# A change to a kernel

A Trainium2 kernel in Tile. Each change is traced through the code before it is run; then its result is given, and at the end why.

## The inputs

From the reference program:

~~~python
D_MODEL = 2048
BATCH = 1
SEQ = 512
DEPTH = 2
N_MIXERS = 2
N_FOX_LAYERS = (DEPTH + 1) // 2
N_RET_LAYERS = DEPTH // 2
FOX_HEAD_DIM = 128
FOX_HEADS = D_MODEL // FOX_HEAD_DIM
FOX_WIDTH = FOX_HEADS * FOX_HEAD_DIM
FOX_BLOCK = 128
FOX_IN_COLS = 4 * FOX_WIDTH + FOX_HEADS
RET_QK_DIM = 256
RET_HEADS = D_MODEL // RET_QK_DIM
RET_V_DIM = 2 * RET_QK_DIM
RET_QK_WIDTH = RET_HEADS * RET_QK_DIM
RET_V_WIDTH = RET_HEADS * RET_V_DIM
RET_CHUNK = 128
RET_IN_COLS = 2 * RET_QK_WIDTH + 2 * RET_V_WIDTH
ROPE_BASE = 10000.0
LN_EPS = 1e-5
GN_EPS = 1e-6
QK_EPS = 1e-6
DEEPNORM_ALPHA = (2.0 * DEPTH) ** 0.25
DEEPNORM_BETA = (8.0 * DEPTH) ** -0.25
kernel_name = "fox_retnet_interleaved_deepnorm"
_drawn_inputs = setup_inputs
def setup_inputs(seed: int = 0) -> dict:
    key = jax.random.key(seed)
    ks = jax.random.split(key, 10)
    std_in = D_MODEL ** -0.5
    fox_col_scale = jnp.ones((FOX_IN_COLS,), jnp.float32).at[2 * FOX_WIDTH:3 * FOX_WIDTH].set(DEEPNORM_BETA)
    ret_col_scale = jnp.ones((RET_IN_COLS,), jnp.float32).at[
        2 * RET_QK_WIDTH:2 * RET_QK_WIDTH + RET_V_WIDTH].set(DEEPNORM_BETA)
    x = jax.random.normal(ks[0], (BATCH, SEQ, D_MODEL), jnp.float32)
    fox_w_in = jax.random.normal(ks[1], (N_FOX_LAYERS, D_MODEL, FOX_IN_COLS), jnp.float32) * std_in * fox_col_scale
    fox_b_f = 3.0 + 0.5 * jax.random.normal(ks[2], (N_FOX_LAYERS, FOX_HEADS), jnp.float32)
    fox_q_gain = 1.0 + 0.02 * jax.random.normal(ks[3], (N_FOX_LAYERS, FOX_HEAD_DIM), jnp.float32)
    fox_k_gain = 1.0 + 0.02 * jax.random.normal(ks[4], (N_FOX_LAYERS, FOX_HEAD_DIM), jnp.float32)
    fox_w_out = (jax.random.normal(ks[5], (N_FOX_LAYERS, FOX_WIDTH, D_MODEL), jnp.float32)
                 * (FOX_WIDTH ** -0.5) * DEEPNORM_BETA)
    ret_w_in = jax.random.normal(ks[6], (N_RET_LAYERS, D_MODEL, RET_IN_COLS), jnp.float32) * std_in * ret_col_scale
    ret_w_out = (jax.random.normal(ks[7], (N_RET_LAYERS, RET_V_WIDTH, D_MODEL), jnp.float32)
                 * (RET_V_WIDTH ** -0.5) * DEEPNORM_BETA)
    ln_gain = 1.0 + 0.02 * jax.random.normal(ks[8], (DEPTH, D_MODEL), jnp.float32)
    ln_bias = 0.02 * jax.random.normal(ks[9], (DEPTH, D_MODEL), jnp.float32)
    return {"x": x, "fox_w_in": fox_w_in, "fox_b_f": fox_b_f, "fox_q_gain": fox_q_gain,
            "fox_k_gain": fox_k_gain, "fox_w_out": fox_w_out, "ret_w_in": ret_w_in,
            "ret_w_out": ret_w_out, "ln_gain": ln_gain, "ln_bias": ln_bias}
def setup_inputs(seed=0):
    import zlib
    import numpy as np
    out = dict(_drawn_inputs(seed))
    spreads = {}
    factors = {'fox_b_f': 55.256, 'fox_q_gain': 31.324, 'fox_k_gain': 87.062}
    for name, (base, spread) in spreads.items():
        noise = np.random.default_rng([zlib.crc32(name.encode()), seed]).standard_normal(out[name].shape)
        drawn = base * np.exp(spread * noise) if base else spread * noise
        out[name] = __import__('jax').numpy.asarray(drawn.astype(out[name].dtype))
    for name, factor in factors.items():
        out[name] = (out[name] * factor).astype(out[name].dtype)
    return out
~~~

## The kernel

This version passes the check below.

~~~python
from collections import deque
from contextlib import ExitStack
from functools import partial
import numpy as np
import concourse.bass as bass
import concourse.tile as tile
from concourse import mybir
from concourse.masks import make_identity, make_causal_mask
from concourse._compat import with_exitstack
F32 = mybir.dt.float32
F32R = mybir.dt.float32r
I32 = mybir.dt.int32
AF = mybir.ActivationFunctionType
ALU = mybir.AluOpType
AX = mybir.AxisListType
P = 128
D = 2048
S = 512
KT = D // P
ST = S // P
FH = 16
RH = 8
LN_EPS = 1e-5
GN_EPS = 1e-6
QK_EPS = 1e-6
ALPHA = 4.0 ** 0.25
FOX_SCALE = P ** -0.5
NEG = -1e30
@with_exitstack
def trunk(ctx: ExitStack, tc: tile.TileContext, xT, x, fw_in, fb_f, columns, fw_out, rw_in, rw_out,
          ln_g, ln_b, rot, decay, out):
    nc = tc.nc
    pool = ctx.enter_context(tc.tile_pool(name="sb", bufs=1))
    psum = ctx.enter_context(tc.tile_pool(name="ps", bufs=1, space=bass.MemoryType.PSUM))
    dram = ctx.enter_context(tc.tile_pool(name="dr", bufs=1, space=bass.MemoryType.DRAM))
    def f32(t):
        return t.bitcast(F32)
    def sb8(name, dt=F32, bufs=1, tag=None):
        return pool.tile([P, 4, 512], dt, name=name, tag=tag or name, bufs=bufs)
    def sb2(name, dt=F32, bufs=2, tag=None):
        return pool.tile([P, 512], dt, name=name, tag=tag or name, bufs=bufs)
    def acc():
        return psum.tile([P, 512], F32, name="acc", tag="acc", bufs=5)
    def mmp():
        return psum.tile([P, 512], F32, name="mmp", tag="mmp", bufs=3)
    def trp():
        return mmp().rearrange("p (a b) -> p a b", a=4)
    ident = pool.tile([P, P], F32, name="ident")
    make_identity(nc, ident)
    causal = pool.tile([P, P], F32, name="causal")
    make_causal_mask(nc, causal, NEG)
    cols = pool.tile([P, 2 + 2 * KT], F32, name="cols")
    gq, gk = cols[:, 0:1], cols[:, 1:2]
    bf = pool.tile([FH, 1], F32, name="bf")
    pending = deque()
    def tick():
        if pending:
            piece = pending.popleft()
            if piece is not None:
                piece()
    def finish_pending():
        while pending:
            tick()
    def rsqrt(dst, src, n, scale, eps):
        v = pool.tile([P, n], F32, name="rsq_v", tag=f"rsq_v{n}", bufs=2)
        t = pool.tile([P, n], F32, name="rsq_t", tag=f"rsq_t{n}", bufs=2)
        nc.vector.tensor_scalar(v, src, scale, eps, op0=ALU.mult, op1=ALU.add)
        nc.vector.tensor_scalar(t.bitcast(I32), v.bitcast(I32), 1, None, op0=ALU.logical_shift_right)
        nc.vector.tensor_scalar(dst.bitcast(I32), t.bitcast(I32), -1.0, float(0x5F3759DF),
                                op0=ALU.mult, op1=ALU.add)
        for _ in range(3):
            nc.vector.tensor_mul(t, dst, dst)
            nc.vector.tensor_mul(t, t, v)
            nc.vector.tensor_scalar(t, t, -0.5, 1.5, op0=ALU.mult, op1=ALU.add)
            nc.vector.tensor_mul(dst, dst, t)
    def split(src, h, l):
        nc.scalar.activation(h, src, AF.Copy)
        nc.vector.tensor_sub(l, src, f32(h))
    def weights(parts, h=None, l=None):
        raw = pool.tile([P, 512], F32, name="w_raw", tag="w_raw", bufs=4)
        n = 0
        for w in parts:
            m = w.shape[1]
            nc.sync.dma_start(raw[:, n:n + m], w)
            n += m
        if h is None:
            h = pool.tile([P, 512], F32R, name="w_h", tag="w_h", bufs=3)
            l = pool.tile([P, 512], F32R, name="w_l", tag="w_l", bufs=3)
        split(raw, h, l)
        return h, l
    def mm3(ps, a, b, start, stop):
        nc.tensor.matmul(ps, a[0], b[0], start=start, stop=False)
        nc.tensor.matmul(ps, a[0], b[1], start=False, stop=False)
        nc.tensor.matmul(ps, a[1], b[0], start=False, stop=stop)
    def activations():
        return [pool.tile([P, KT, S], F32R, name=f"act_{i}", tag=f"act_{i}") for i in "hl"]
    act = activations()
    def load_x(k):
        raw = sb2("x_raw", tag="nat", bufs=4)
        nc.sync.dma_start(raw, xT[k * P:(k + 1) * P, :])
        split(raw, act[0][:, k], act[1][:, k])
        if k == 3:
            nc.sync.dma_start(cols, columns)
            nc.sync.dma_start(bf, fb_f.rearrange("a h -> h a"))
    def project_rows(src, cols, before=None, blocks=range(ST)):
        ps = [acc() for _ in blocks]
        for k in range(KT):
            if before is not None:
                before(k)
            w = weights([src[k * P:(k + 1) * P, c] for c in cols])
            for p, s in zip(ps, blocks):
                mm3(p, [t[:, k, s * P:(s + 1) * P] for t in act], w, k == 0, k == KT - 1)
            tick()
        return ps
    def project_cols(src, cols):
        ps = [acc() for _ in range(4)]
        for k in range(KT):
            w = weights([src[k * P:(k + 1) * P, c] for c in cols])
            for e in range(4):
                mm3(ps[e], [t[:, e * P:(e + 1) * P] for t in w], [t[:, k] for t in act], k == 0, k == KT - 1)
            tick()
        return ps
    z = pool.tile([P, ST, D], F32, name="z")
    def add_to_z(s, c, ps, first=False):
        zs = z[:, s, c * 512:(c + 1) * 512]
        if first:
            nc.vector.scalar_tensor_tensor(zs, zs, ALPHA, ps, op0=ALU.mult, op1=ALU.add)
        else:
            nc.vector.tensor_add(zs, zs, ps)
    def project_out(y, src, rows, first=False):
        n = y[0].shape[1]
        for c in range(4):
            ps = [acc() for _ in range(ST)]
            for k in range(n):
                w = weights([src[rows + k * P:rows + (k + 1) * P, c * 512:(c + 1) * 512]])
                for s in range(ST):
                    mm3(ps[s], [t[:, k, s * P:(s + 1) * P] for t in y], w, k == 0, k == n - 1)
                tick()
            for s in range(ST):
                add_to_z(s, c, ps[s], first)
    def project_out_last(y, src, rows, hold, finish):
        n = y[0].shape[1]
        for k in range(n):
            for c in range(4):
                weights([src[rows + k * P:rows + (k + 1) * P, c * 512:(c + 1) * 512]],
                        hold[k][0][:, c], hold[k][1][:, c])
        for s in range(ST):
            st = pool.tile([P, 4, 6], F32, name="ln_st", tag="ln_st", bufs=2)
            for c in range(4):
                ps = acc()
                for k in range(n):
                    mm3(ps, [t[:, k, s * P:(s + 1) * P] for t in y], [t[:, c] for t in hold[k]],
                        k == 0, k == n - 1)
                add_to_z(s, c, ps)
                nc.vector.bn_stats(st[:, c], z[:, s, c * 512:(c + 1) * 512])
            mv = pool.tile([P, 2], F32, name="ln_mv", tag="ln_mv", bufs=2)
            nc.vector.bn_aggr(mv, st)
            r = pool.tile([P, 1], F32, name="ln_r", tag="ln_r", bufs=2)
            rsqrt(r, mv[:, 1:2], 1, 1.0, LN_EPS)
            for c in range(4):
                finish(s, c, z[:, s, c * 512:(c + 1) * 512], mv[:, 0:1], r)
    def forget():
        ps = mmp()
        wf = pool.tile([P, KT, FH], F32, name="wf", tag="w_raw", bufs=4)
        nc.sync.dma_start(wf, fw_in[:, 4 * D:].rearrange("(k p) h -> p k h", p=P))
        wfh = pool.tile([P, KT, FH], F32R, name="wfh", tag="w_h", bufs=3)
        wfl = pool.tile([P, KT, FH], F32R, name="wfl", tag="w_l", bufs=3)
        split(wf, wfh, wfl)
        for k in range(KT):
            mm3(ps[:FH], (wfh[:, k], wfl[:, k]), [t[:, k] for t in act], k == 0, k == KT - 1)
        nf = lambda n, tag: sb2("fg_" + n, bufs=2, tag=tag)[:FH]
        f, a, u, c = nf("f", "y"), nf("a", "y"), nf("u", "p"), nf("c", "p")
        nc.scalar.activation(f, ps[:FH], AF.Identity, bias=bf)
        nc.scalar.activation(a, f, AF.Abs)
        nc.scalar.activation(a, a, AF.Exp, scale=-1.0)
        nc.vector.tensor_scalar(u, a, 1.0, None, op0=ALU.add)
        nc.scalar.activation(c, u, AF.Ln)
        nc.vector.tensor_scalar(u, u, -1.0, None, op0=ALU.add)
        nc.vector.tensor_sub(a, a, u)
        nc.vector.tensor_add(c, c, a)
        nc.vector.tensor_scalar(f, f, 0.0, None, op0=ALU.min)
        nc.vector.tensor_sub(c, f, c)
        o = u
        n = 1
        while n < S:
            nc.vector.tensor_copy(o[:, :n], c[:, :n])
            nc.vector.tensor_add(o[:, n:], c[:, n:], c[:, :S - n])
            c, o = o, c
            n *= 2
        rows = dram.tile([FH, S], F32, name="c_rows")
        nc.sync.dma_start(rows, c)
        ctok = pool.tile([P, ST, FH], F32, name="c_tok")
        def turn():
            ct = trp()
            for s in range(ST):
                nc.tensor.transpose(ct[:, s, :FH], c[:, s * P:(s + 1) * P], ident[:FH, :FH])
            nc.vector.tensor_copy(ctok, ct[:, :, :FH])
        pending.append(turn)
        return rows, ctok
    def normed(ps, gain, dst):
        ss = pool.tile([P, ST, 4], F32, name="rms_ss", tag="rms_ss", bufs=2)
        raw = [sb2("nat", bufs=4) for _ in range(ST)]
        for s in range(ST):
            nc.scalar.activation(raw[s], ps[s], AF.Copy)
        for s in range(ST):
            sq = sb2("sq", tag="tmp", bufs=2)
            nc.scalar.activation(sq, raw[s], AF.Square)
            nc.vector.reduce_sum(ss[:, s], sq.rearrange("p (h d) -> p h d", h=4), axis=AX.X)
        r = pool.tile([P, ST, 4], F32, name="rms_r", tag="rms_r", bufs=2)
        rsqrt(r.rearrange("p a b -> p (a b)"), ss.rearrange("p a b -> p (a b)"), 4 * ST, 1.0 / P, QK_EPS)
        for s in range(ST):
            v = raw[s].rearrange("p (h d) -> p h d", h=4)
            nc.vector.tensor_mul(v, v, r[:, s, :, None].to_broadcast([P, 4, P]))
        def turn(s):
            t = trp()
            for h in range(4):
                nc.tensor.transpose(t[:, h], raw[s][:, h * P:(h + 1) * P], ident)
            nc.vector.tensor_scalar(dst[:, :, s * P:(s + 1) * P], t, gain, None, op0=ALU.mult)
        pending.extend([None] * 5 + [partial(turn, s) for s in range(ST)])
    def fox_scores(heads, qT, kT, rows, ctok):
        pT = [sb8("pT", bufs=2) for _ in heads]
        cb, p = {}, {}
        def rows_of(i, q):
            head = heads[i]
            if q == 0:
                cb[i] = sb2("cb")
                nc.sync.dma_start(cb[i], rows[head:head + 1, :].to_broadcast([P, S]))
            j = head % 4
            n = (q + 1) * P
            ps = mmp()
            nc.tensor.matmul(ps[:, :n], qT[:, j, q * P:(q + 1) * P], kT[:, j, :n], start=True, stop=True)
            t = sb2("t", tag="tmp", bufs=2)
            nc.scalar.activation(t[:, :n], ps[:, :n], AF.Identity, scale=FOX_SCALE,
                                 bias=ctok[:, q, head:head + 1])
            nc.vector.tensor_sub(t[:, :n], t[:, :n], cb[i][:, :n])
            nc.vector.tensor_add(t[:, n - P:n], t[:, n - P:n], causal)
            m = pool.tile([P, 4], F32, name="sm", tag="sm", bufs=4)
            nc.vector.reduce_max(m[:, 0:1], t[:, :n], axis=AX.X)
            nc.vector.tensor_scalar(m[:, 1:2], m[:, 0:1], -1.0, None, op0=ALU.mult)
            p[i, q] = sb2("p")
            nc.scalar.activation(p[i, q][:, :n], t[:, :n], AF.Exp, bias=m[:, 1:2], accum_out=m[:, 2:3])
            nc.vector.reciprocal(m[:, 3:4], m[:, 2:3])
            nc.vector.tensor_scalar(p[i, q][:, :n], p[i, q][:, :n], m[:, 3:4], 0.5, op0=ALU.mult, op1=ALU.mult)
        def turn(i, q):
            tp = trp()
            for k in range(q + 1):
                nc.tensor.transpose(tp[:, k], p[i, q][:, k * P:(k + 1) * P], ident)
            nc.scalar.activation(pT[i][:, :q + 1, q * P:(q + 1) * P], tp[:, :q + 1], AF.Copy)
        steps = [(i, q) for i in range(len(heads)) for q in range(ST)]
        def step(n):
            if n >= 2:
                turn(*steps[n - 2])
            if n < len(steps):
                rows_of(*steps[n])
        pending.extend(partial(step, n) for n in range(len(steps) + 2))
        return pT
    def twice_silu(dst, ps):
        th = sb2("th", tag="tmp", bufs=2)
        nc.scalar.activation(th, ps, AF.Tanh, scale=0.5)
        nc.vector.scalar_tensor_tensor(dst, th, 1.0, ps, op0=ALU.add, op1=ALU.mult)
    def halves(i):
        t = pool.tile([P, 2, 2, S], F32R, name=f"y{i}", tag=f"y{i}")
        return t[:, 0], t[:, 1]
    def fox_group(g, prev):
        sl = lambda i: [slice(i * D + g * 512, i * D + (g + 1) * 512)]
        ps = project_rows(fw_in, sl(1), load_x if g == 0 else None)
        finish_pending()
        kT = sb8("kT", tag="qk_a")
        normed(ps, gk, kT)
        if g == 0:
            fox_group.c = forget()
        ps = project_rows(fw_in, sl(0))
        finish_pending()
        qT = sb8("qT", tag="qk_b")
        normed(ps, gq, qT)
        if g == 0:
            nc.sync.dma_start(z, x.rearrange("(s p) d -> p s d", p=P))
        pT = fox_scores([4 * g, 4 * g + 1], qT, kT, *fox_group.c)
        v = sb8("v")
        for s, ps in enumerate(project_rows(fw_in, sl(2))):
            nc.scalar.activation(v[:, s], ps, AF.Copy)
        sg = sb8("sg")
        for j, ps in enumerate(project_cols(fw_in, sl(3))):
            twice_silu(sg[:, j], ps)
        finish_pending()
        def head_out(j, pT, y):
            ps = mmp()
            for k in range(ST):
                nc.tensor.matmul(ps[:, k * P:], v[:, k, j * P:(j + 1) * P], pT[:, k, k * P:],
                                 start=k == 0, stop=k == ST - 1)
            t = sb2("y")
            nc.vector.tensor_mul(t, ps, sg[:, j])
            split(t, y[0][:, j % 2], y[1][:, j % 2])
        y0, y1 = halves(0), halves(1)
        def second():
            pT = fox_scores([4 * g + 2, 4 * g + 3], qT, kT, *fox_group.c)
            pending.extend([partial(head_out, 2, pT[0], y1), partial(head_out, 3, pT[1], y1)])
        if prev is None:
            head_out(0, pT[0], y0)
            head_out(1, pT[1], y0)
            second()
        else:
            pending.extend([None, partial(head_out, 0, pT[0], y0), partial(head_out, 1, pT[1], y0), second])
            project_out(prev, fw_out, g * 512 - 256)
        project_out(y0, fw_out, g * 512, g == 0)
        return y1
    y = None
    for g in range(4):
        y = fox_group(g, y)
    finish_pending()
    act = activations()
    def to_columns(s, c, zs, mean, r):
        nc.vector.tensor_scalar(zs, zs, mean, r, op0=ALU.subtract, op1=ALU.mult)
        def turn():
            ps = trp()
            for i in range(4):
                nc.tensor.transpose(ps[:, i], zs[:, i * P:(i + 1) * P], ident)
            t = sb2("hT", tag="nat", bufs=4).rearrange("p (i s) -> p i s", i=4)
            for i in range(4):
                k = c * 4 + i
                nc.scalar.activation(t[:, i], ps[:, i], AF.Identity, scale=cols[:, 2 + k:3 + k],
                                     bias=cols[:, 2 + KT + k:3 + KT + k])
            sl = (slice(None), slice(c * 4, c * 4 + 4), slice(s * P, (s + 1) * P))
            nc.scalar.activation(act[0][sl], t, AF.Copy)
            nc.gpsimd.tensor_sub(act[1][sl], t, f32(act[0][sl]))
        if s < 2:
            turn()
        else:
            pending.append(turn)
    hold = [[sb8("hold", F32R, tag=t, bufs=2 if t == "pT" else 1) for t in p] for p in (("qk_a", "qk_b"), ("pT", "pT"))]
    project_out_last(y, fw_out, 14 * P, hold, to_columns)
    cos = sb2("cos", tag="p")
    nc.sync.dma_start(cos, rot[0])
    sin = sb2("sin", tag="p")
    nc.sync.dma_start(sin, rot[1])
    def rotate(dst, t1, t2):
        a, b, c, d = (sb2("rope", bufs=4, tag="nat") for _ in range(4))
        nc.vector.tensor_mul(a, t1, cos)
        nc.vector.tensor_mul(b, t2, sin)
        nc.vector.tensor_mul(c, t1, sin)
        nc.vector.tensor_mul(d, t2, cos)
        nc.vector.tensor_sub(dst[:, 0], a, b)
        nc.vector.tensor_add(dst[:, 1], c, d)
    def finish_residual():
        for c in range(4):
            cs = slice(c * 512, (c + 1) * 512)
            g, b = sb2("ln_g", tag="y"), sb2("ln_b", tag="y")
            nc.sync.dma_start(g, ln_g[0:1, cs].to_broadcast([P, 512]))
            nc.sync.dma_start(b, ln_b[0:1, cs].to_broadcast([P, 512]))
            for s in range(ST):
                zs = z[:, s, cs]
                nc.vector.tensor_mul(zs, zs, g)
                nc.vector.tensor_add(zs, zs, b)
    def ret_head(h, prev):
        last = h == RH - 1
        v = sb8("v_h", F32R, tag="v"), sb8("v_l", F32R, tag="pT", bufs=2)
        inner = sb8("inner_h", F32R, tag="pT", bufs=2), sb8("inner_l", F32R, tag="sg")
        o = sb8("o", tag="qk_a")
        mv = pool.tile([P, ST, 2], F32, name="gn_mv", tag="gn_mv", bufs=2)
        def values(blocks=range(ST)):
            c0 = 2 * D + h * 512
            ps = project_rows(rw_in, [slice(c0, c0 + 512)], blocks=blocks)
            for s, p in zip(blocks, ps):
                split(p, v[0][:, s], v[1][:, s])
        def queries_keys():
            ps = project_cols(rw_in, [slice(D + h * 256, D + (h + 1) * 256), slice(h * 256, (h + 1) * 256)])
            finish_pending()
            raw = sb8("qk_raw", tag="qk_b")
            for i in range(4):
                nc.scalar.activation(raw[:, i], ps[i], AF.Copy)
            qk = sb8("qk", tag="qk_a")
            rotate(qk[:, 0:2], raw[:, 0], raw[:, 1])
            rotate(qk[:, 2:4], raw[:, 2], raw[:, 3])
            dec = sb2("dec", tag="cb")
            nc.sync.dma_start(dec, decay[h])
            def scores(k):
                n = S - k * P
                ps = mmp()
                for i in range(2):
                    nc.tensor.matmul(ps[:, :n], qk[:, i, k * P:(k + 1) * P], qk[:, 2 + i, k * P:],
                                     start=i == 0, stop=i == 1)
                t = sb2("in", tag="y")
                nc.vector.tensor_mul(t[:, :n], ps[:, :n], dec[:, :n])
                split(t[:, :n], inner[0][:, k, k * P:], inner[1][:, k, k * P:])
            pending.extend([None] * 4 + [partial(scores, k) for k in range(ST)])
        def mix(q):
            ps = mmp()
            for k in range(q + 1):
                mm3(ps, [t[:, k, q * P:(q + 1) * P] for t in inner], [t[:, k] for t in v], k == 0, k == q)
            nc.scalar.activation(o[:, q], ps, AF.Copy)
            st = pool.tile([P, 6], F32, name="gn_st", tag="gn_st", bufs=2)
            nc.vector.bn_stats(st, o[:, q])
            nc.vector.bn_aggr(mv[:, q], st)
        def norm():
            r = pool.tile([P, ST], F32, name="gn_r", tag="gn_r", bufs=2)
            var = pool.tile([P, ST], F32, name="gn_var", tag="gn_var", bufs=2)
            nc.vector.tensor_copy(var, mv[:, :, 1])
            rsqrt(r, var, ST, 1.0, GN_EPS)
            nc.vector.tensor_scalar(r, r, 0.5, None, op0=ALU.mult)
            for q in range(ST):
                nc.vector.tensor_scalar(o[:, q], o[:, q], mv[:, q, 0:1], r[:, q:q + 1],
                                        op0=ALU.subtract, op1=ALU.mult)
        if h == 0:
            values((0, 1))
            values((2, 3))
            queries_keys()
            finish_residual()
        else:
            queries_keys()
            values()
        pending.extend([partial(mix, q) for q in range(ST)] + [norm])
        if prev is not None and not last:
            project_out(prev, rw_out, (h - 1) * 512, h == 1)
        c0 = 4 * D + h * 512
        gate = project_rows(rw_in, [slice(c0, c0 + 512)])
        finish_pending()
        y = [sb8("ry", F32R, tag="pT", bufs=2) if last else sb8("ry", F32R, tag=f"y{i}") for i in range(2)]
        for q in range(ST):
            sg = sb2("rsg", tag="nat", bufs=4)
            twice_silu(sg, gate[q])
            nc.vector.tensor_mul(o[:, q], o[:, q], sg)
        def turn(q):
            t = trp()
            for i in range(4):
                nc.tensor.transpose(t[:, i], o[:, q, i * P:(i + 1) * P], ident)
            sl = (slice(None), slice(None), slice(q * P, (q + 1) * P))
            split(t, y[0][sl], y[1][sl])
        pending.extend([None, None] + [partial(turn, q) for q in range(ST)])
        if last:
            project_out(prev, rw_out, (h - 1) * 512)
        return y
    y = None
    for h in range(RH):
        y = ret_head(h, y)
    finish_pending()
    wh, wl = activations()
    g = sb8("ln_gain", tag="sg").rearrange("p a b -> p (a b)")
    b = sb8("ln_bias", tag="v").rearrange("p a b -> p (a b)")
    nc.sync.dma_start(g, ln_g[1:2, :].to_broadcast([P, D]))
    nc.sync.dma_start(b, ln_b[1:2, :].to_broadcast([P, D]))
    def store(s, c, zs, mean, r):
        cs = slice(c * 512, (c + 1) * 512)
        nc.vector.scalar_tensor_tensor(zs, zs, mean, g[:, cs], op0=ALU.subtract, op1=ALU.mult)
        nc.vector.scalar_tensor_tensor(zs, zs, r, b[:, cs], op0=ALU.mult, op1=ALU.add)
        nc.sync.dma_start(out[s * P:(s + 1) * P, cs], zs)
    hold = [(wh[:, 4 * k:4 * k + 4], wl[:, 4 * k:4 * k + 4]) for k in range(4)]
    project_out_last(y, rw_out, (RH - 1) * 512, hold, store)
def tables():
    freq = (10000.0 ** (-np.arange(0, 256, 2) / 256.0)).astype(np.float32)
    ang = freq[:, None] * np.arange(S, dtype=np.float32)[None, :]
    rot = np.stack([np.cos(ang.astype(np.float64)), np.sin(ang.astype(np.float64))]).astype(np.float32)
    lg = np.log1p(-np.exp2(-5.0 - np.arange(RH)))
    diff = np.arange(S)[None, :] - np.arange(P)[:, None]
    dec = np.where(diff >= 0, np.exp(np.maximum(diff, 0)[None] * lg[:, None, None]), 0.0) * 256 ** -0.5
    return rot, dec.astype(np.float32)
def kernel(x, fox_w_in, fox_b_f, fox_q_gain, fox_k_gain, fox_w_out, ret_w_in, ret_w_out, ln_gain, ln_bias):
    import concourse.bacc as bacc
    from concourse.bass_utils import run_bass_kernel_spmd
    rot, dec = tables()
    columns = [np.asarray(a).reshape(-1, P).T for a in (fox_q_gain, fox_k_gain, ln_gain[0], ln_bias[0])]
    columns = np.concatenate(columns, axis=1)
    arrays = {
        "xT": np.ascontiguousarray(np.asarray(x)[0].T), "x": np.asarray(x)[0],
        "fw_in": np.asarray(fox_w_in)[0], "fb_f": fox_b_f, "columns": columns,
        "fw_out": np.asarray(fox_w_out)[0], "rw_in": np.asarray(ret_w_in)[0], "rw_out": np.asarray(ret_w_out)[0],
        "ln_g": ln_gain, "ln_b": ln_bias, "rot": rot, "decay": dec,
    }
    arrays = {k: np.ascontiguousarray(v) for k, v in arrays.items()}
    nc = bacc.Bacc("TRN2", target_bir_lowering=False, num_devices=1)
    args = [nc.dram_tensor(f"in_{k}", v.shape, F32, kind="ExternalInput").ap() for k, v in arrays.items()]
    out = nc.dram_tensor("out", (S, D), F32, kind="ExternalOutput").ap()
    with tile.TileContext(nc) as tc:
        trunk(tc, *args, out)
    r = run_bass_kernel_spmd(nc, [{f"in_{k}": v for k, v in arrays.items()}], core_ids=[0])
    return r.results[0]["out"].reshape(1, S, D)
~~~

## The check

Each version is built for the chip and then run in the instruction-level simulator with its race detector on. The run must end, and the outputs must be finite and agree with the reference within bounds. A version can fail by a data race, a semaphore race, a deadlock, NaN or inf, wrong values, a read of memory that it has not written, or a refusal by the build. The simulator fills memory that was never written with NaN and refuses most reads of bytes that still belong to an earlier tile. Tile gives a tile its slot at its first write; tiles of one tag take their slots in the order in which the code first writes them, while other ready work may be reordered; a deadlock over slots is found when the kernel is built.

## Change 1, to the kernel above

~~~diff
--- before.py
+++ after.py
@@ -40,9 +40,9 @@
     def sb2(name, dt=F32, bufs=2, tag=None):
         return pool.tile([P, 512], dt, name=name, tag=tag or name, bufs=bufs)
     def acc():
-        return psum.tile([P, 512], F32, name="acc", tag="acc", bufs=5)
+        return psum.tile([P, 512], F32, name="acc", tag="acc", bufs=6)
     def mmp():
-        return psum.tile([P, 512], F32, name="mmp", tag="mmp", bufs=3)
+        return psum.tile([P, 512], F32, name="mmp", tag="mmp", bufs=2)
     def trp():
         return mmp().rearrange("p (a b) -> p a b", a=4)
     ident = pool.tile([P, P], F32, name="ident")
@@ -62,17 +62,19 @@
         while pending:
             tick()
     def rsqrt(dst, src, n, scale, eps):
-        v = pool.tile([P, n], F32, name="rsq_v", tag=f"rsq_v{n}", bufs=2)
+        h = pool.tile([P, n], F32, name="rsq_h", tag=f"rsq_h{n}", bufs=2)
         t = pool.tile([P, n], F32, name="rsq_t", tag=f"rsq_t{n}", bufs=2)
-        nc.vector.tensor_scalar(v, src, scale, eps, op0=ALU.mult, op1=ALU.add)
-        nc.vector.tensor_scalar(t.bitcast(I32), v.bitcast(I32), 1, None, op0=ALU.logical_shift_right)
-        nc.vector.tensor_scalar(dst.bitcast(I32), t.bitcast(I32), -1.0, float(0x5F3759DF),
+        nc.vector.tensor_scalar(h, src, 0.5 * scale, 0.5 * eps, op0=ALU.mult, op1=ALU.add)
+        nc.vector.tensor_scalar(t.bitcast(I32), h.bitcast(I32), 1, None, op0=ALU.logical_shift_right)
+        nc.vector.tensor_scalar(dst.bitcast(I32), t.bitcast(I32), -1.0, float(0x5EF759DF - 2 ** 31),
                                 op0=ALU.mult, op1=ALU.add)
         for _ in range(3):
-            nc.vector.tensor_mul(t, dst, dst)
-            nc.vector.tensor_mul(t, t, v)
-            nc.vector.tensor_scalar(t, t, -0.5, 1.5, op0=ALU.mult, op1=ALU.add)
-            nc.vector.tensor_mul(dst, dst, t)
+            if n == 1:
+                nc.vector.scalar_tensor_tensor(t, dst, dst, h, op0=ALU.mult, op1=ALU.mult)
+            else:
+                nc.vector.tensor_mul(t, dst, dst)
+                nc.vector.tensor_mul(t, t, h)
+            nc.vector.scalar_tensor_tensor(dst, t, 1.5, dst, op0=ALU.subtract, op1=ALU.mult)
     def split(src, h, l):
         nc.scalar.activation(h, src, AF.Copy)
         nc.vector.tensor_sub(l, src, f32(h))
@@ -102,12 +104,12 @@
         if k == 3:
             nc.sync.dma_start(cols, columns)
             nc.sync.dma_start(bf, fb_f.rearrange("a h -> h a"))
-    def project_rows(src, cols, before=None, blocks=range(ST)):
+    def project_rows(src, cols, before=None, blocks=range(ST), ready=()):
         ps = [acc() for _ in blocks]
         for k in range(KT):
             if before is not None:
                 before(k)
-            w = weights([src[k * P:(k + 1) * P, c] for c in cols])
+            w = ready[k] if k < len(ready) else weights([src[k * P:(k + 1) * P, c] for c in cols])
             for p, s in zip(ps, blocks):
                 mm3(p, [t[:, k, s * P:(s + 1) * P] for t in act], w, k == 0, k == KT - 1)
             tick()
@@ -127,24 +129,24 @@
             nc.vector.scalar_tensor_tensor(zs, zs, ALPHA, ps, op0=ALU.mult, op1=ALU.add)
         else:
             nc.vector.tensor_add(zs, zs, ps)
-    def project_out(y, src, rows, first=False):
+    def project_out(y, src, rows, first=False, blocks=range(ST)):
         n = y[0].shape[1]
         for c in range(4):
-            ps = [acc() for _ in range(ST)]
+            ps = [acc() for _ in blocks]
             for k in range(n):
                 w = weights([src[rows + k * P:rows + (k + 1) * P, c * 512:(c + 1) * 512]])
-                for s in range(ST):
-                    mm3(ps[s], [t[:, k, s * P:(s + 1) * P] for t in y], w, k == 0, k == n - 1)
+                for p, s in zip(ps, blocks):
+                    mm3(p, [t[:, k, s * P:(s + 1) * P] for t in y], w, k == 0, k == n - 1)
                 tick()
-            for s in range(ST):
-                add_to_z(s, c, ps[s], first)
-    def project_out_last(y, src, rows, hold, finish):
+            for p, s in zip(ps, blocks):
+                add_to_z(s, c, p, first)
+    def hold_weights(src, rows, hold):
+        for k, parts in enumerate(hold):
+            for c in range(4):
+                weights([src[rows + k * P:rows + (k + 1) * P, c * 512:(c + 1) * 512]], *(t[:, c] for t in parts))
+    def project_out_last(y, hold, finish, blocks=range(ST)):
         n = y[0].shape[1]
-        for k in range(n):
-            for c in range(4):
-                weights([src[rows + k * P:rows + (k + 1) * P, c * 512:(c + 1) * 512]],
-                        hold[k][0][:, c], hold[k][1][:, c])
-        for s in range(ST):
+        for s in blocks:
             st = pool.tile([P, 4, 6], F32, name="ln_st", tag="ln_st", bufs=2)
             for c in range(4):
                 ps = acc()
@@ -153,12 +155,9 @@
                         k == 0, k == n - 1)
                 add_to_z(s, c, ps)
                 nc.vector.bn_stats(st[:, c], z[:, s, c * 512:(c + 1) * 512])
-            mv = pool.tile([P, 2], F32, name="ln_mv", tag="ln_mv", bufs=2)
+            mv = pool.tile([P, 2], F32, name="ln_mv", tag="ln_mv", bufs=4)
             nc.vector.bn_aggr(mv, st)
-            r = pool.tile([P, 1], F32, name="ln_r", tag="ln_r", bufs=2)
-            rsqrt(r, mv[:, 1:2], 1, 1.0, LN_EPS)
-            for c in range(4):
-                finish(s, c, z[:, s, c * 512:(c + 1) * 512], mv[:, 0:1], r)
+            finish(s, mv)
     def forget():
         ps = mmp()
         wf = pool.tile([P, KT, FH], F32, name="wf", tag="w_raw", bufs=4)
@@ -279,87 +278,113 @@
         v = sb8("v")
         for s, ps in enumerate(project_rows(fw_in, sl(2))):
             nc.scalar.activation(v[:, s], ps, AF.Copy)
+        o = []
+        def mix(j, pT):
+            ps = mmp()
+            for k in range(ST):
+                nc.tensor.matmul(ps[:, k * P:], v[:, k, j * P:(j + 1) * P], pT[:, k, k * P:],
+                                 start=k == 0, stop=k == ST - 1)
+            return ps
+        def mixed(j):
+            o.append(sb2("o", tag="y"))
+            nc.scalar.activation(o[j], mix(j, pT[j]), AF.Copy)
+        pending.extend([partial(mixed, 0), partial(mixed, 1),
+                        lambda: pT.extend(fox_scores([4 * g + 2, 4 * g + 3], qT, kT, *fox_group.c))])
         sg = sb8("sg")
         for j, ps in enumerate(project_cols(fw_in, sl(3))):
             twice_silu(sg[:, j], ps)
         finish_pending()
-        def head_out(j, pT, y):
-            ps = mmp()
-            for k in range(ST):
-                nc.tensor.matmul(ps[:, k * P:], v[:, k, j * P:(j + 1) * P], pT[:, k, k * P:],
-                                 start=k == 0, stop=k == ST - 1)
-            t = sb2("y")
-            nc.vector.tensor_mul(t, ps, sg[:, j])
+        def gated(j, t, o, y):
+            nc.vector.tensor_mul(t, o, sg[:, j])
             split(t, y[0][:, j % 2], y[1][:, j % 2])
         y0, y1 = halves(0), halves(1)
-        def second():
-            pT = fox_scores([4 * g + 2, 4 * g + 3], qT, kT, *fox_group.c)
-            pending.extend([partial(head_out, 2, pT[0], y1), partial(head_out, 3, pT[1], y1)])
-        if prev is None:
-            head_out(0, pT[0], y0)
-            head_out(1, pT[1], y0)
-            second()
-        else:
-            pending.extend([None, partial(head_out, 0, pT[0], y0), partial(head_out, 1, pT[1], y0), second])
+        for j in range(2):
+            gated(j, o[j], o[j], y0)
+        pending.extend(partial(lambda j: gated(j, sb2("y"), mix(j, pT[j]), y1), j) for j in (2, 3))
+        if g == 3:
+            hold = [[sb8("hold", F32R, tag=t) for t in ("qk_a", "qk_b")]]
+            hold_weights(fw_out, 14 * P, hold)
+        if prev is not None:
             project_out(prev, fw_out, g * 512 - 256)
-        project_out(y0, fw_out, g * 512, g == 0)
-        return y1
+        if g < 3:
+            project_out(y0, fw_out, g * 512, g == 0)
+            return y1
+        finish_pending()
+        hold.append([sb8("hold", F32R, tag="pT", bufs=2) for _ in range(2)])
+        return y0, y1, hold
     y = None
     for g in range(4):
         y = fox_group(g, y)
-    finish_pending()
+    y0, y1, hold = y
     act = activations()
-    def to_columns(s, c, zs, mean, r):
-        nc.vector.tensor_scalar(zs, zs, mean, r, op0=ALU.subtract, op1=ALU.mult)
-        def turn():
+    def to_columns(s, mv):
+        def turn(c):
+            zs = z[:, s, c * 512:(c + 1) * 512]
             ps = trp()
             for i in range(4):
                 nc.tensor.transpose(ps[:, i], zs[:, i * P:(i + 1) * P], ident)
             t = sb2("hT", tag="nat", bufs=4).rearrange("p (i s) -> p i s", i=4)
             for i in range(4):
                 k = c * 4 + i
-                nc.scalar.activation(t[:, i], ps[:, i], AF.Identity, scale=cols[:, 2 + k:3 + k],
-                                     bias=cols[:, 2 + KT + k:3 + KT + k])
+                g, b = cols[:, 2 + k:3 + k], cols[:, 2 + KT + k:3 + KT + k]
+                if s >= 2 or c % 2:
+                    nc.vector.tensor_scalar(t[:, i], ps[:, i], g, b, op0=ALU.mult, op1=ALU.add)
+                else:
+                    nc.scalar.activation(t[:, i], ps[:, i], AF.Identity, scale=g, bias=b)
             sl = (slice(None), slice(c * 4, c * 4 + 4), slice(s * P, (s + 1) * P))
             nc.scalar.activation(act[0][sl], t, AF.Copy)
             nc.gpsimd.tensor_sub(act[1][sl], t, f32(act[0][sl]))
-        if s < 2:
-            turn()
-        else:
-            pending.append(turn)
-    hold = [[sb8("hold", F32R, tag=t, bufs=2 if t == "pT" else 1) for t in p] for p in (("qk_a", "qk_b"), ("pT", "pT"))]
-    project_out_last(y, fw_out, 14 * P, hold, to_columns)
+        r = pool.tile([P, 1], F32, name="ln_r", tag="ln_r", bufs=2)
+        rsqrt(r, mv[:, 1:2], 1, 1.0, LN_EPS)
+        for c in range(4):
+            zs = z[:, s, c * 512:(c + 1) * 512]
+            nc.vector.tensor_scalar(zs, zs, mv[:, 0:1], r, op0=ALU.subtract, op1=ALU.mult)
+        if s == 0:
+            pending.extend([None, None])
+        for c in range(4):
+            pending.extend([partial(turn, c), None] if s >= 2 else [partial(turn, c)])
+    def value_columns(h):
+        return [slice(2 * D + h * 512, 2 * D + (h + 1) * 512)]
+    hold_weights(fw_out, 15 * P, hold[1:])
+    project_out(y0, fw_out, 12 * P, blocks=(0, 1))
+    project_out_last(y1, hold, to_columns, (0, 1))
+    project_out(y0, fw_out, 12 * P, blocks=(2, 3))
+    finish_pending()
+    ready = [weights([rw_in[k * P:(k + 1) * P, c] for c in value_columns(0)]) for k in range(3)]
+    project_out_last(y1, hold, to_columns, (2, 3))
     cos = sb2("cos", tag="p")
     nc.sync.dma_start(cos, rot[0])
     sin = sb2("sin", tag="p")
     nc.sync.dma_start(sin, rot[1])
-    def rotate(dst, t1, t2):
+    def rotate(t1, t2):
         a, b, c, d = (sb2("rope", bufs=4, tag="nat") for _ in range(4))
         nc.vector.tensor_mul(a, t1, cos)
         nc.vector.tensor_mul(b, t2, sin)
         nc.vector.tensor_mul(c, t1, sin)
         nc.vector.tensor_mul(d, t2, cos)
-        nc.vector.tensor_sub(dst[:, 0], a, b)
-        nc.vector.tensor_add(dst[:, 1], c, d)
+        nc.vector.tensor_sub(a, a, b)
+        nc.vector.tensor_add(c, c, d)
+        return a, c
     def finish_residual():
-        for c in range(4):
+        gb = {}
+        def part(c, s):
             cs = slice(c * 512, (c + 1) * 512)
-            g, b = sb2("ln_g", tag="y"), sb2("ln_b", tag="y")
-            nc.sync.dma_start(g, ln_g[0:1, cs].to_broadcast([P, 512]))
-            nc.sync.dma_start(b, ln_b[0:1, cs].to_broadcast([P, 512]))
-            for s in range(ST):
-                zs = z[:, s, cs]
-                nc.vector.tensor_mul(zs, zs, g)
-                nc.vector.tensor_add(zs, zs, b)
+            if s == 0:
+                gb[c] = sb2("ln_g", tag="y"), sb2("ln_b", tag="y")
+                for t, src in zip(gb[c], (ln_g, ln_b)):
+                    nc.sync.dma_start(t, src[0:1, cs].to_broadcast([P, 512]))
+            zs = z[:, s, cs]
+            nc.vector.tensor_mul(zs, zs, gb[c][0])
+            nc.vector.tensor_add(zs, zs, gb[c][1])
+        pending.extend(partial(part, c, s) for c in range(4) for s in range(ST))
     def ret_head(h, prev):
         last = h == RH - 1
         v = sb8("v_h", F32R, tag="v"), sb8("v_l", F32R, tag="pT", bufs=2)
-        inner = sb8("inner_h", F32R, tag="pT", bufs=2), sb8("inner_l", F32R, tag="sg")
+        inner = sb8("inner_h", F32R, tag="pT", bufs=2), sb8("inner_l", F32R, tag="qk_b")
         o = sb8("o", tag="qk_a")
         mv = pool.tile([P, ST, 2], F32, name="gn_mv", tag="gn_mv", bufs=2)
-        def values(blocks=range(ST)):
-            c0 = 2 * D + h * 512
-            ps = project_rows(rw_in, [slice(c0, c0 + 512)], blocks=blocks)
+        def values(blocks=range(ST), ready=()):
+            ps = project_rows(rw_in, value_columns(h), blocks=blocks, ready=ready)
             for s, p in zip(blocks, ps):
                 split(p, v[0][:, s], v[1][:, s])
         def queries_keys():
@@ -368,21 +393,24 @@
             raw = sb8("qk_raw", tag="qk_b")
             for i in range(4):
                 nc.scalar.activation(raw[:, i], ps[i], AF.Copy)
-            qk = sb8("qk", tag="qk_a")
-            rotate(qk[:, 0:2], raw[:, 0], raw[:, 1])
-            rotate(qk[:, 2:4], raw[:, 2], raw[:, 3])
+            qk = sb8("qk_h", F32R, tag="qk_a"), sb8("qk_l", F32R, tag="sg")
+            def turn(i):
+                for j, t in enumerate(rotate(raw[:, i], raw[:, i + 1])):
+                    split(t, *(p[:, i + j] for p in qk))
             dec = sb2("dec", tag="cb")
             nc.sync.dma_start(dec, decay[h])
             def scores(k):
                 n = S - k * P
+                m = max(n, 256)
                 ps = mmp()
                 for i in range(2):
-                    nc.tensor.matmul(ps[:, :n], qk[:, i, k * P:(k + 1) * P], qk[:, 2 + i, k * P:],
-                                     start=i == 0, stop=i == 1)
+                    mm3(ps[:, :m], [t[:, i, k * P:(k + 1) * P] for t in qk],
+                        [t[:, 2 + i, S - m:] for t in qk], i == 0, i == 1)
                 t = sb2("in", tag="y")
-                nc.vector.tensor_mul(t[:, :n], ps[:, :n], dec[:, :n])
+                nc.vector.tensor_mul(t[:, :n], ps[:, m - n:m], dec[:, :n])
                 split(t[:, :n], inner[0][:, k, k * P:], inner[1][:, k, k * P:])
-            pending.extend([None] * 4 + [partial(scores, k) for k in range(ST)])
+            pending.extend([partial(turn, 0), None, partial(turn, 2), None, None, None, None]
+                           + [partial(scores, k) for k in range(ST)])
         def mix(q):
             ps = mmp()
             for k in range(q + 1):
@@ -401,10 +429,11 @@
                 nc.vector.tensor_scalar(o[:, q], o[:, q], mv[:, q, 0:1], r[:, q:q + 1],
                                         op0=ALU.subtract, op1=ALU.mult)
         if h == 0:
-            values((0, 1))
+            values((0, 1), ready)
+            finish_pending()
             values((2, 3))
+            finish_residual()
             queries_keys()
-            finish_residual()
         else:
             queries_keys()
             values()
@@ -438,13 +467,22 @@
     b = sb8("ln_bias", tag="v").rearrange("p a b -> p (a b)")
     nc.sync.dma_start(g, ln_g[1:2, :].to_broadcast([P, D]))
     nc.sync.dma_start(b, ln_b[1:2, :].to_broadcast([P, D]))
-    def store(s, c, zs, mean, r):
-        cs = slice(c * 512, (c + 1) * 512)
-        nc.vector.scalar_tensor_tensor(zs, zs, mean, g[:, cs], op0=ALU.subtract, op1=ALU.mult)
-        nc.vector.scalar_tensor_tensor(zs, zs, r, b[:, cs], op0=ALU.mult, op1=ALU.add)
-        nc.sync.dma_start(out[s * P:(s + 1) * P, cs], zs)
+    def store(s, mv):
+        r = pool.tile([P, 1], F32, name="ln_r", tag="ln_r", bufs=2)
+        rsqrt(r, mv[:, 1:2], 1, 1.0, LN_EPS)
+        for c in range(4):
+            cs = slice(c * 512, (c + 1) * 512)
+            zs = z[:, s, cs]
+            nc.vector.scalar_tensor_tensor(zs, zs, mv[:, 0:1], g[:, cs], op0=ALU.subtract, op1=ALU.mult)
+            if s < ST - 1:
+                nc.scalar.activation(zs, zs, AF.Copy, scale=r)
+                nc.gpsimd.tensor_add(zs, zs, b[:, cs])
+            else:
+                nc.vector.scalar_tensor_tensor(zs, zs, r, b[:, cs], op0=ALU.mult, op1=ALU.add)
+            nc.sync.dma_start(out[s * P:(s + 1) * P, cs], zs)
     hold = [(wh[:, 4 * k:4 * k + 4], wl[:, 4 * k:4 * k + 4]) for k in range(4)]
-    project_out_last(y, rw_out, (RH - 1) * 512, hold, store)
+    hold_weights(rw_out, (RH - 1) * 512, hold)
+    project_out_last(y, hold, store)
 def tables():
     freq = (10000.0 ** (-np.arange(0, 256, 2) / 256.0)).astype(np.float32)
     ang = freq[:, None] * np.arange(S, dtype=np.float32)[None, :]
~~~

### Trace

1. Hunks in order.
- `acc` goes from 5 to 6 PSUM slots and `mmp` from 3 to 2.
- `rsqrt` works on h = v/2 with a new magic constant and fused steps (tags `rsq_h{n}`, `rsq_t{n}`).
- `project_rows` takes `ready`, `project_out` takes `blocks`, and `hold_weights` is split from `project_out_last`, whose `finish(s, mv)` now does rsqrt. `ln_mv` has 4 slots.
- Fox groups: heads 0 and 1 are mixed during the gate projection into tag `y`. Heads 2 and 3 are queued before `project_out(prev)`. Group 3 returns y0, y1 and hold.
- `to_columns` queues its turns and shares work with Vector. The last fox output runs in two row halves. Three value weights are preloaded.
- Retention: q/k become F32R pairs (tags `qk_a`, `sg`), `inner_l` moves to `qk_b`, and scores widen to at least 256 columns. The residual is queued.
- `store` uses Scalar and GpSimd for s < 3.

2. PSUM and SBUF space. 6 + 2 = 8 tiles of 2048 B make eight banks exactly.
SBUF per partition: act 65536, z 32768, qk_a/qk_b/v/sg 32768, pT 16384, y0/y1 16384, w_raw 8192, w_h and w_l 12288, nat 8192, y/p/tmp/cb 16384, ident and causal 1024. The sum is 209920.
Small tiles padded to 32 B add: cols 160, bf 32, c_tok 256, rms 256, sm 128, rsq 512, ln_st 192, ln_mv 128, ln_r 64, gn 256. That is 1984, total 211904, against about 212,800. It fits with about 900 B left; the growth is 64 B.

3. Does rsqrt end with the right sign and value? For v = 1, h = 0.5 = 0x3F000000 and the shift gives 0x1F800000. 0x5EF759DF minus that is 0x3F7759DF; subtracting 2^31 gives bits 0xBF7759DF, about -0.966, the old guess negated.
As an integer the sum stays near -1.08e9, inside int32. The immediate, -554214945, is rounded by at most tens of units, harmless in a seed.
Each trip computes `(t - 1.5) * dst` with t = h·y², which is -(1.5 - 0.5vy²)y. The sign goes negative, positive, negative, positive over three trips. The result is positive and has had three Newton steps, as before.

4. Is `scalar_tensor_tensor(t, dst, dst, h, ...)` legal? It runs only for n == 1, so the scalar is a [P, 1] fp32 operand, and all inputs lie in SBUF. Callers with n = 16 and n = 4 take the other branch. For partition starts, every operand begins at 0, so the quadrant rule holds.

5. Group 0 queue. `normed` for q leaves 9 entries and `fox_scores` adds 10. The value projection ticks 16, leaving 3. Then come mixed(0), mixed(1) and the lambda, whose call adds 10 more: 16 entries against 16 ticks, then `finish_pending()`.
v is copied before `project_cols`, so `mix` reads written data. pT[0] and pT[1] are complete after the 3 leftover steps. The second pair of pT tiles is first written two steps into the second `fox_scores`, after both mixes, so its two slots come free. `pT.extend` has run before heads 2 and 3 use pT[2] and pT[3].

6. Tag `y`: o[0] and o[1] hold both slots until `gated(j, o[j], o[j], y0)`. Nothing in the second `fox_scores` takes tag `y`; it uses pT, cb, tmp, sm and p, and mmp in PSUM. Heads 2 and 3 then take new tiles. mmp needs one bank per score, mix or transpose, each with a reader that needs no later mmp tile. Two suffice.

7. Tag `y1`, one slot. In group 1 the queue is just head 2 and head 3. `project_out(prev, ...)` ticks after c = 0, k = 0, so code writes the new y1 while 7 of 8 read steps of the old y1 still follow. Is that a cycle?
The new write, `nc.scalar.activation(h, src, AF.Copy)`, waits for the old tile's release, which needs the later matmuls. Those need w_raw, w_h and w_l slots, acc banks and the old y1; their evacuation needs z. None depends on the new y1, on head 2's `y` tile or on its mmp bank, already drained by `tensor_mul`. Later weight splits may be scheduled ahead of the blocked write since they are other ready work. Head 3's t takes the second `y` slot, and no further `y` tile comes in the group. The wait resolves; old data is never overwritten since these are separate tiles. This closes only because ready work passes a blocked write. Groups 2 and 3 repeat the shape.

8. Group 3 weights. hold[0] takes qk_a and qk_b; kT and qT were last read in scores that `finish_pending()` flushed. Rows are 14·128. hold[1] takes both pT slots, first written after heads 2 and 3 are mixed, rows 15·128. prev rows start at 3·512 - 256 = 1280 = head 10. y0 rows are 12·128, covered as (0, 1) then (2, 3), each block before its `project_out_last`. Every contribution to z is added once.

9. `to_columns`. For s = 0, 1: two None and 8 turns, with 8 ticks in the second `project_out` and then `finish_pending()`. `ready` then takes 3 w_h and 3 w_l slots; `project_out_last` for (2, 3) takes none, so nothing starves.
Blocks 2 and 3 queue 16 entries, matched by 16 ticks of `values((0, 1), ready)`, which reads only columns of s = 0, 1. `finish_pending()` precedes `values((2, 3))`. The scaling reads two fp32 pointer scalars and one PSUM tensor on Vector, which the Trainium skill's PSUM page permits. GpSimd touches only SBUF t and act.

10. Residual: 16 parts are queued after `values((2, 3))`, when all turns have read z, and drained in the 16 ticks of `queries_keys`. Each c takes two `y` tiles, finished before the next c. The first addition with ALPHA comes at h = 1, afterwards.

11. Retention slots. raw (qk_b) is last read in `turn(2)`, before `scores(0)` first writes inner_l in qk_b. qk_h (qk_a) is last read in scores(3), before mix(0) writes o. qk_l in sg is free of the fox gate by then. At h = 1, o of h = 0 is read by transposes flushed before the new qk_h. inner_h and v_l of h = 1 follow the mixes of h = 0. Head 7 puts ry in pT after its mixes are flushed.
Rotation's four nat tiles: a and c are split before the next four are needed.

12. Score columns. k = 0: n = m = 512. k = 2: 256. k = 3: n = 128, m = 256; rhs is columns 256 to 511 and the read is `ps[:, 128:256]`, queries 384 to 511. All 256 are written by the start matmul. Keys are e = 0, 1 and queries e = 2, 3, as the turns for i = 0 and 2 keep. The three-product form keeps near-fp32 accuracy.

13. `store`: Scalar multiplies by r in place, GpSimd adds the DMA-written b, then the DMA stores. The tile tracker orders these accesses to z. The arithmetic is (z - mean)·g·r + b, as before. ACTIVATE takes a per-partition scale pointer; whether Copy restricts it the Trainium skill's ScalarE page does not say outright, although it describes scale as a general operand.

14. Weighing: no certain fault was found. The riskiest access is the early first write of y1 in step 7, closed by `project_out(prev, fw_out, g * 512 - 256)` depending on nothing from the new tile. Copy with a pointer scale and the narrow SBUF margin are lesser risks. The forecast is a pass.

Verdict before the run: it passes the check (chance of passing: 84 in 100).

### Result

The version passed the check.

## Why change 1 passed

A near version deadlocked:

~~~text
DeadlockException: Deadlock detected!
Tile cb_3371 (needed by I-3372, InstDMACopy from kernel.py::226) is waiting for a slot of tag 'cb' (without tag= or offset=, a tile's tag is its name) of pool 'sb' (bufs=2); all of that tag's slots are held by cb_2968, cb_3106.
Tile y_1865 (needed by I-1866, InstTensorTensor from kernel.py::299) is waiting for a slot of tag 'y' (without tag= or offset=, a tile's tag is its name) of pool 'sb' (bufs=2); all of that tag's slots are held by o_1475, o_1500.
[cut]
~~~

From that version to this one (the hunks that bear on the fault; 9 others are left out):

~~~diff
--- before.py
+++ after.py
@@ -295,12 +295,14 @@
             twice_silu(sg[:, j], ps)
         finish_pending()
-        def gated(j, o, y):
-            t = sb2("y")
+        def gated(j, t, o, y):
             nc.vector.tensor_mul(t, o, sg[:, j])
             split(t, y[0][:, j % 2], y[1][:, j % 2])
         y0, y1 = halves(0), halves(1)
         for j in range(2):
-            gated(j, o[j], y0)
-        pending.extend(partial(lambda j: gated(j, mix(j, pT[j]), y1), j) for j in (2, 3))
+            gated(j, o[j], o[j], y0)
+        pending.extend(partial(lambda j: gated(j, sb2("y"), mix(j, pT[j]), y1), j) for j in (2, 3))
+        if g == 3:
+            hold = [[sb8("hold", F32R, tag=t) for t in ("qk_a", "qk_b")]]
+            hold_weights(fw_out, 14 * P, hold)
         if prev is not None:
             project_out(prev, fw_out, g * 512 - 256)
~~~

Tag `y` has two slots, and `mixed(0)` and `mixed(1)` fill both with `o[0]` and `o[1]`. Each is released only after its last reader: in the near version the `tensor_mul` in `gated`, in this version the `tensor_sub` in the `split` that follows it. This version calls `gated(j, o[j], o[j], y0)`, so the product overwrites `o[j]` in its own slot and asks for no third one. After the two calls both tiles are free, and heads 2 and 3 can take `sb2("y")`, their input being the PSUM tile from `mix`.

The near version wrote `t = sb2("y")` inside `gated` for heads 0 and 1 too. Its message says `y_1865`, needed by `I-1866`, an `InstTensorTensor`, waits while `o_1475` and `o_1500` hold the tag. The multiply that would release `o[0]` is the instruction waiting for the slot: a cycle of one, which no reordering opens. The `cb_3371` wait is likely downstream of it; the cut message does not show the chain. The deciding rule, that a tile takes its slot at first write and keeps it until its readers finish, comes from the tool's slot rules and the message.

The kernel before the change had no `o` tiles in tag `y`: `head_out` multiplied straight from PSUM.

The early `y1` write also holds, because the reads of the old `y1` need nothing from the new one and ready work may pass the blocked write.

The trace in hindsight. The forecast was right. Step 6 decided it: `o[0]` and `o[1]` hold both slots until `gated(j, o[j], o[j], y0)`, and heads 2 and 3 take new tiles afterwards. It did not spell out that an output in a fresh `y` tile would close a cycle, and step 14 ranked the `y1` write higher. Recounted: 211904 B with about 900 B left, 16 entries against 16 ticks in group 0, seed bits 0xBF7759DF, and 7 of 8 read steps after the first tick. The pass settles, for the build and simulator, step 7's blocked `y1` write, step 13's Copy with a pointer scale, and the SBUF margin. Chip behaviour is not run.

To carry over. When intermediates are parked in a tag until a later step consumes them, count that tag's slots at the consuming instruction: if its output is a new tile of the same tag and the parked inputs hold every slot, it waits on itself, whereas writing in place does not.
